# A change to a kernel

A Trainium2 kernel in raw Bass. Each change is traced through the code before it is run; then its result is given, and at the end why.

## The inputs

From the reference program:

~~~python
D_MODEL = 1024
BATCH = 1
SEQ = 512
DEPTH = 2
DEC_BATCH = 8
DEC_SEQ = 1
PAST_LEN = 1024
PAGE_SIZE = 128
ROPE_THETA = 10000.0
LN_EPS = 1e-5
NEG_INF = -1e30
ALPHA = (2 * DEPTH) ** 0.25
BETA = (8 * DEPTH) ** -0.25
N_EVEN = (DEPTH + 1) // 2
N_ODD = DEPTH // 2
WINDOW = 128
SWA_HEADS = 8
SWA_KV_HEADS = 2
SWA_HEAD_DIM = 64
SWA_GROUP = SWA_HEADS // SWA_KV_HEADS
RET_HEADS = 8
RET_DK = 64
RET_DV = 64
RET_CHUNK = 128
SWA_Q_W = SWA_HEADS * SWA_HEAD_DIM
SWA_KV_W = SWA_KV_HEADS * SWA_HEAD_DIM
RET_QK_W = RET_HEADS * RET_DK
RET_V_W = RET_HEADS * RET_DV
EVEN_SPLITS = (SWA_Q_W, SWA_KV_W, SWA_KV_W, RET_QK_W, RET_QK_W, RET_V_W, RET_V_W)
EVEN_IN_W = SWA_Q_W + 2 * SWA_KV_W + 2 * RET_QK_W + 2 * RET_V_W
EVEN_OUT_W = SWA_Q_W + RET_V_W
MLA_HEADS = 8
MLA_Q_RANK = 256
MLA_KV_RANK = 128
MLA_NOPE = 64
MLA_ROPE = 32
MLA_V = 64
MLA_IN_W = MLA_Q_RANK + MLA_KV_RANK + MLA_ROPE
MLA_ROW_W = MLA_KV_RANK + MLA_ROPE
Q_BLOCK = 128
N_MEM = 256
MEM_HEADS = 4
MOE_TOP_K = 2
~~~

The reference program's inputs, by name, type and shape:

~~~text
x_prompt: float32 [1, 512, 1024]
x_sample: float32 [8, 1, 1024]
mem_prompt: float32 [1, 256, 1024]
cache_swa_k: float32 [1, 8, 128, 2, 64]
cache_swa_v: float32 [1, 8, 128, 2, 64]
state_ret: float32 [1, 8, 8, 64, 64]
cache_mla: float32 [1, 80, 128, 160]
page_table: int32 [8, 8]
cache_mem_k: float32 [2, 8, 256, 4, 64]
cache_mem_v: float32 [2, 8, 256, 4, 64]
w_in_even: float32 [1, 1024, 2816]
swa_sink: float32 [1, 8]
ret_gn_g: float32 [1, 512]
ret_gn_b: float32 [1, 512]
w_out_even: float32 [1, 1024, 1024]
w_in_odd: float32 [1, 1024, 416]
mla_q_norm: float32 [1, 256]
mla_kv_norm: float32 [1, 128]
w_uq: float32 [1, 256, 768]
w_uk: float32 [1, 128, 8, 64]
w_uv: float32 [1, 128, 8, 64]
w_out_odd: float32 [1, 512, 1024]
w_mem_q: float32 [2, 1024, 256]
w_mem_k: float32 [2, 1024, 256]
w_mem_v: float32 [2, 1024, 256]
w_mem_o: float32 [2, 256, 1024]
moe_w_group: float32 [2, 1024, 4]
moe_b_group: float32 [2, 4]
moe_w_router: float32 [2, 1024, 16]
moe_b_router: float32 [2, 16]
moe_w_in: float32 [2, 16, 1024, 512]
moe_w_out: float32 [2, 16, 256, 1024]
ln_g: float32 [2, 3, 1024]
ln_b: float32 [2, 3, 1024]
~~~

## The kernel

This version passes the check below. Parts that the changes do not touch are left out, as marked.

~~~python
from contextlib import ExitStack
import numpy as np
import concourse.bass as bass
from concourse import mybir
F32 = mybir.dt.float32
I32 = mybir.dt.int32
U32 = mybir.dt.uint32
ALU = mybir.AluOpType
ACT = mybir.ActivationFunctionType
AX = mybir.AxisListType
P = 128
D = 1024
KD = D // P
SEQ = 512
DB = 8
T = SEQ + DB
HALF = T // 2
NT = 5
ROWS = [128, 128, 128, 128, 8]
# ... lines 20 to 27 left out
ROW_W = 160
# ... lines 29 to 38 left out
def tile_cols(t):
    return slice(t * P, t * P + ROWS[t])
# ... lines 41 to 87 left out
    before = np.arange(NE)[None, :] < np.arange(NE)[:, None]
# ... lines 89 to 97 left out
SWA_BLOCKS = [(n, 4 * kv, 4, 128 if n == 0 else 256) for n in range(4) for kv in range(2)]
MEM_BLOCKS = [(n, 0, 4, 256) for n in range(4)]
MLA_BLOCKS = [(n, h, 2, 128 * (n + 1)) for n in range(4) for h in range(0, 8, 2)]
def pipelined(first, second, third, n):
    out = [(first, 0)] + ([(first, 1)] if n > 1 else [])
    for i in range(n):
        out.append((second, i))
        if i + 2 < n:
# ... lines 106 to 111 stand in the diff
def expert_order():
    out = [("X", 0), ("X", 1), ("H", 0)]
    for e in range(NE):
        out += [("X", e + 2)] if e + 2 < NE else []
# ... lines 116 to 121 stand in the diff
    jobs += [("memT", m) for m in range(2)]
# ... lines 123 to 138 stand in the diff
            for t in range(NT):
                jobs += [("oin", t)] + ([("oinT", t - 1)] if t else [])
# ... lines 141 to 144 left out
            for t in range(NT):
                jobs += ([("qrope", t)] if t else []) + ([("qrT", t - 1)] if t else [])
            jobs += [("qrT", 4)]
# ... lines 148 to 159 stand in the diff
        if l == 0:
            jobs += [("xT", 2, t) for t in range(NT)]
    return jobs
def decoder_step(nc, io, outs):
    (y_prompt, y_sample, swa_k_p, swa_v_p, ret_p, mla_p, mem_k_p, mem_v_p,
     swa_k_s, swa_v_s, ret_s, mla_s) = outs
# ... lines 166 to 168 left out
    W = []
# ... lines 170 to 176 left out
    for i, last in enumerate(ein_last):
# ... lines 178 to 206 left out
    for n, (name, src, shape, last) in enumerate(W):
        slots = range(SLOTS + EXTRA_SLOTS if name[0] in ("wi", "wo") else SLOTS)
        slot = min(slots, key=lambda q: J[W[held[q][-1]][3]] if q in held else -1)
        before = held.setdefault(slot, [])
# ... lines 211 to 214 left out
    with ExitStack() as ctx:
# ... lines 216 to 222 left out
        xT = sb("xT", [P, KD, T])
        oT = xT
        ident = sb("ident", [P, P])
# ... lines 226 to 237 left out
        lnb = sb("lnb", [P, 2, D])
# ... lines 239 to 243 left out
        pbuf = sb("pbuf", [P, 2, 1024])
# ... lines 245 to 254 left out
        rstd = sb("rstd", [P, 2, 1])
# ... lines 256 to 258 left out
        def part(*dims, at0=None):
            n = int(np.prod(dims))
            o = at[0] if at0 is None else at0
            if at0 is None:
                at[0] += n
                assert at[0] <= ARENA, at[0]
            v = arena[:, o:o + n]
            names = "abcde"[:len(dims)]
            if len(dims) > 1:
                v = v.rearrange("p (" + " ".join(names) + ") -> p " + " ".join(names),
                                **{c: d for c, d in zip(names, dims)})
            return v
        qaT = part(4, T)
        kaD = part(2, T)
        qrT = part(4, T)
        krT = part(4, T)
        v_tok = part(NT, 640)
# ... lines 276 to 282 left out
        S = part(4, 64)
# ... lines 284 to 287 left out
        Kw = part(8, P)
        Vw = part(8, P)
        ka_tok = part(P)
        ks_tok = part(512)
        sTs = part(64)
# ... lines 293 to 298 stand in the diff
        at[0] = 0
        qmT = part(2, T)
# ... lines 301 to 364 left out
        names = ["x_loaded", "mem_loaded", "const_in", "ident_in", "router_in", "sink_in", "gn_in", "cache_in",
                 "state_in", "newk_in", "kc_in", "vc_in", "odd_in", "ptab_in", "pages_in", "ln_in", "stored",
                 "mk_stored", "var_ready", "rstd_ready", "x_ready", "ln_norm", "swapped", "rope_done", "negmax_ready", "probs_ready",
# ... lines 368 to 374 stand in the diff
        slot_landed = [sem(f"slot_landed{i}") for i in range(SLOTS + EXTRA_SLOTS)]
# ... lines 376 to 379 left out
        n_stored = [0]
        def pair(key):
            return PS[:, J[key] % 4, :]
        def full(eng, key):
            n = J[key]
            eng.wait_ge(pair_full[n % 4], n // 4 + 1)
        def free(ins, key):
            ins.then_inc(pair_free[J[key] % 4], 1)
        def taken(eng, key):
            n = J[key]
            eng.wait_ge(pair_free[n % 4], n // 4 + 1)
        def wview(name):
            n = WI[name]
            shape, slot = W[n][2], PLACE[n][0]
            size = int(np.prod(shape))
            at_ = ARENA - (SLOTS + EXTRA_SLOTS - slot) * PIECE
            v = ring[:, slot, 0:size] if slot < SLOTS else arena[:, at_:at_ + size]
            if len(shape) == 2:
                v = v.rearrange("p (a b) -> p a b", a=shape[0])
            return v
        def landed(eng, name):
            n = WI[name]
            eng.wait_ge(slot_landed[PLACE[n][0]], 16 * (PLACE[n][1] + 1))
# ... lines 403 to 418 left out
        def att_key(kind, step, i):
            return ("mem" + step, int(kind[3]), i) if kind.startswith("mem") else (kind + step, i)
# ... lines 421 to 423 left out
        def _(sp):
            def load(dst, src, signal):
                sp.dma_start(dst, src).then_inc(s[signal], 16)
# ... lines 427 to 432 left out
            def load_piece(n):
# ... lines 434 to 439 left out
                sp.dma_start(wview(name), src).then_inc(slot_landed[slot], 16)
# ... lines 441 to 473 left out
        def _(pool):
# ... lines 475 to 477 left out
            def store(dst, src):
                pool.dma_start(dst, src).then_inc(s["stored"], 16)
                n_stored[0] += 1
# ... lines 481 to 484 left out
            def power(v):
                n_rstd[0] += 1
                pool.wait_ge(s["var_ready"], n_rstd[0])
                pool.tensor_tensor(v, v, small[0:v.shape[0], 36:36 + v.shape[1]], ALU.pow).then_inc(s["rstd_ready"], 1)
            def powers(i):
                for t in range(NT):
                    power(rstd[0:ROWS[t], t % 2, 0:1])
# ... lines 492 to 502 left out
            def dispatch(l):
                for t in range(NT):
                    pool.wait_ge(s["ln_norm"], NT * (3 * l + 1) + t + 1)
                    pool.dma_start(x_rows[t * P:t * P + ROWS[t], :], x[0:ROWS[t], t, :]).then_inc(s["x_out"], 16)
                pool.wait_ge(s["x_out"], 16 * NT * (l + 1))
# ... lines 508 to 553 left out
            for l in range(DEPTH):
# ... lines 555 to 558 left out
                pool.wait_ge(s["stored"], 16 * n_stored[0])
# ... lines 560 to 583 left out
            for n in range(1, 4):
                if n > 1:
                    full(pool, ("retO", n - 1))
                pool.tensor_tensor(qd, qrT[:, :, tile_cols(n)], qdec[:, :, :], ALU.mult).then_inc(s["qd_ready"], 1)
# ... lines 588 to 592 left out
            for j in range(4):
                if j:
# ... lines 595 to 609 stand in the diff
                    load(kvg[:, :], io["mla_kv_norm"][0].partition_broadcast(P), "odd_in")
                    pool.dma_start(qg[:, :], io["mla_q_norm"][0].rearrange("(k p) -> p k", p=P),
                                   allow_slow_non_contiguous=True).then_inc(s["odd_in"], 16)
                    for t in range(NT):
                        power(rms[0:ROWS[t], t % 2, 2:4])
                        pool.wait_ge(s["oin_ready"], t + 1)
                        dst = mla_p[0, 0, t * P:t * P + P] if t < 4 else mla_s[0].rearrange("b s r -> (b s) r")
# ... lines 617 to 624 stand in the diff
# ... lines 625 to 636 left out
            for t in range(NT):
                r = ROWS[t]
                pool.wait_ge(s["ln_norm"], NT * 5 + t + 1)
                pool.tensor_tensor(x[0:r, t, :], x[0:r, t, :], lnb[0:r, 1, :], ALU.add).then_inc(s["x_ready"], 1)
# ... lines 641 to 643 left out
            pool.wait_ge(s["stored"], 16 * n_stored[0])
        @block.tensor
        def _(pe):
            def open_(key):
                n = J[key]
                if n >= 4:
                    pe.wait_ge(pair_free[n % 4], n // 4)
                return PS[:, n % 4, :]
            def close(mm, key):
                mm.then_inc(pair_full[J[key] % 4], 1)
# ... lines 654 to 664 left out
            def by_feature(key, lhs, rhs, nk, out_rows=slice(0, P), start=True, last=True):
                o = pair(key)
                for k in range(nk):
                    for h in range(2):
# ... lines 669 to 675 stand in the diff
                    key = att_key(kind, "S", i)
                    o = open_(key)
                    close(score(i, o, blocks[i]), key)
                def step_t(i):
                    key = att_key(kind, "T", i)
                    o = open_(key)
                    g, w = blocks[i][2:]
                    pe.wait_ge(s["probs_ready"], base + i + 1)
                    b = pbuf[:, (base + i) % 2, :].rearrange("p (g w) -> p g w", g=g)
                    for c in range(w // P):
                        for h in range(g):
                            col = (c * g + h) * P
                            mm = pe.transpose(o[:, col:col + P], b[:, h, c * P:c * P + P], ident[:, :])
                    close(mm, key)
                def step_o(i):
                    key = att_key(kind, "O", i)
                    o = open_(key)
                    taken(pe, att_key(kind, "T", i))
                    g, w = blocks[i][2:]
                    v = pT[:, (base + i) % 2, :].rearrange("p (c g q) -> p c g q", g=g, q=P)
                    close(apply(i, o, blocks[i], v), key)
# ... lines 697 to 702 stand in the diff
# ... lines 703 to 736 left out
            def tokens(key, name, tiles, cols):
                o = open_(key)
                landed(pe, name)
                w = wview(name)
                width = cols.stop - cols.start
                for n, t in enumerate(tiles):
                    for k in range(KD):
                        mm = pe.matmul(o[0:ROWS[t], n * width:n * width + width], xT[:, k, tile_cols(t)], w[:, k, cols],
                                       start=(k == 0), stop=(k == KD - 1))
                close(mm, key)
            def chunks(what, i, j):
                name = ("ein", i + j // 2)
                chunk((what, j), name, plain(name, j % 2))
            for j in range(4):
                chunks("qa", 0, j)
# ... lines 752 to 765 stand in the diff
            for kv in range(2):
                pe.transpose(o[:, 64 * kv:64 * kv + 64], kaD[0:64, kv, 384:512], ident[0:64, 0:64])
# ... lines 768 to 779 left out
            def swa_apply(i, o, blk, v):
                n, h0, g, w = blk
                t0 = max(n - 1, 0)
                for b in range(2):
                    for c in range(w // P):
# ... lines 785 to 806 stand in the diff
                for c in range(chunks):
                    mm = pe.transpose(o[0:count, c * P:c * P + P], src[:, c, :], ident[:, :])
                close(mm, key)
            def from_rows(key, src, count, chunks):
                o = open_(key)
                n_rows[0] += 1
                pe.wait_ge(s["row_probs"], n_rows[0])
                for c in range(chunks):
# ... lines 815 to 833 stand in the diff
                key = ("retG", n)
                o = open_(key)
                r = ROWS[n]
                pe.wait_ge(s["gated_ready"], n + 1)
                for j in range(4):
                    mm = pe.transpose(o[:, j * r:j * r + r], o_t[0:r, n % 2, j * P:j * P + P], ident[0:r, 0:r])
                close(mm, key)
            for n in range(4):
# ... lines 842 to 874 left out
# ... lines 875 to 925 stand in the diff
# ... lines 926 to 946 left out
                pe.wait_ge(s["kc_in"], 16 * DB * (l + 1))
                pe.wait_ge(s["q_wide_ready"], l + 1)
                scores = pair(("msS", l))
                for key in (("kcT", l, 0), ("kcT", l, 1), ("msS", l), ("kcT", l, 2), ("kcT", l, 3), None):
# ... lines 951 to 963 left out
                    for g in (2 * bank, 2 * bank + 1):
                        taken(pe, ("kcT", l, g))
                        for bb in range(2):
                            b = 2 * g + bb
                            r0 = 32 * (b % 4)
                            for hc in range(2):
                                mm = pe.matmul(scores[r0:r0 + 32, 512 * bank:512 * bank + 256], q_wide[:, hc, b, :],
                                               KcT[:, g % 2, bb, hc, :], start=(hc == 0), stop=(hc == 1),
# ... lines 972 to 977 stand in the diff
                pe.wait_ge(s["row_probs"], n_rows[0])
                for bank in range(2):
                    for c in range(2):
# ... lines 981 to 986 stand in the diff
                pe.wait_ge(s["vc_in"], 16 * DB * (l + 1))
                for b in range(DB):
                    for h in range(4):
                        for c in range(2):
                            mm = pe.matmul(o[64 * (h % 2):64 * (h % 2) + 64, 8 * (h // 2) + b:8 * (h // 2) + b + 1],
# ... lines 992 to 998 stand in the diff
# ... lines 999 to 1085 left out
            def latent_attention():
# ... lines 1087 to 1162 left out
                                       start=False, stop=True, **({"tile_position": (b, 0)} if b == 96 else {}))
# ... lines 1164 to 1177 left out
                wide = lambda r0: {"tile_position": (0, 96)} if r0 == 96 else {}
# ... lines 1179 to 1243 left out
                for j in range(4):
                    key = ("uv", j)
                    open_(key)
                    for q in range(2):
                        h = 2 * j + q
# ... lines 1249 to 1262 stand in the diff
            experts(1)
        CHUNKS = [(("qa", j), qaT[:, j, :]) for j in range(4)] + [(("ka", j), kaD[:, j, :]) for j in range(2)]
# ... lines 1265 to 1275 left out
        def gate_views(i, m):
            o = pair(("g", i, m))
            if m == 0:
                return g_s[:, 0:4, 256 * i:256 * i + 256], o.rearrange("p (t n) -> p t n", t=4)
            return g_s[0:8, 4, 256 * i:256 * i + 256], o[0:8, 0:256]
        @block.scalar
        def _(act):
            def copy(dst, src):
                return act.activation(dst, src, ACT.Copy)
            def take(key, dst, src):
                full(act, key)
                free(copy(dst, src(pair(key)) if callable(src) else src), key)
# ... lines 1288 to 1299 left out
                    take(("xT", i, t), xT[:, :, tile_cols(t)], lambda o: o[:, 0:KD * r].rearrange("p (k q) -> p k q", k=KD))
# ... lines 1301 to 1312 left out
            def swap(i):
                key = CHUNKS[i][0]
                full(act, key)
                if i >= 2:
                    act.wait_ge(s["rope_done"], i - 1)
                for q in range(4):
                    a, b = 32 * q, 32 * (q ^ 1)
                    ins = copy(halves(swapb[a:a + 32, i % 2, :]), halves(pair(key)[b:b + 32, :]))
                ins.then_inc(s["swapped"], 1)
            for i in range(6):
                swap(i)
            key = ("va",)
# ... lines 1325 to 1346 stand in the diff
                    n = base + i
# ... lines 1348 to 1356 left out
                def outputs(i):
                    n, h0, g, w = blocks[i]
                    cols = g * w
                    take(att_key(kind, "T", i), pT[:, (base + i) % 2, 0:cols], lambda o: o[:, 0:cols])
# ... lines 1361 to 1366 stand in the diff
                exps(0)
# ... lines 1368 to 1373 stand in the diff
                n_rows[0] += 1
                act.wait_ge(s["row_neg"], n_rows[0])
                if sink:
# ... lines 1377 to 1392 stand in the diff
            for n in range(3):
                take_gated(n)
            full(act, ("skT",))
# ... lines 1396 to 1405 stand in the diff
                    q = 64 * (h % 2)
                    ins = copy(q_wide[q:q + 64, h // 2, :, h], qmT[q:q + 64, h // 2, 512:520])
                ins.then_inc(s["q_wide_ready"], 1)
# ... lines 1409 to 1419 left out
            def experts(l):
# ... lines 1421 to 1465 left out
                for t in range(NT):
# ... lines 1467 to 1469 left out
                    act.activation(v, v, ACT.Copy, scale=rs[0:r, 8, t:t + 1]).then_inc(s["y_scaled"], 1)
            def latent_attention():
# ... lines 1472 to 1482 left out
                for t in range(NT):
# ... lines 1484 to 1486 left out
                    if t:
                        act.wait_ge(s["sq_done"], t)
                    act.activation(scratch[0:r, 0:256], pair(key)[0:r, 0:256], ACT.Square, accum_out=rms[0:r, t % 2, 0:1])
                    act.activation(scratch[0:r, 256:384], pair(key)[0:r, 256:384], ACT.Square,
                                   accum_out=rms[0:r, t % 2, 1:2]).then_inc(s["sq_done"], 1)
# ... lines 1492 to 1499 left out
                    take(("qrT", t), qrT2[:, :, tile_cols(t)], lambda o: o[:, 0:256].rearrange("p (c q) -> p c q", c=2))
                taken(act, ("ql", 6))
                taken(act, ("ql", 7))
                act.wait_ge(s["qrS_zero"], 1)
# ... lines 1504 to 1549 left out
        def _(dve):
            steps = [0]
            def link(ins):
                ins.then_inc(s["vec_step"], 1)
# ... lines 1554 to 1576 stand in the diff
                    n = base + i
# ... lines 1578 to 1608 left out
                for i in range(len(blocks)):
# ... lines 1610 to 1615 stand in the diff
                full(dve, key)
# ... lines 1617 to 1621 left out
                link(dve.scalar_tensor_tensor(c(25), c(24), SCALE["swa"], sinkr[:, :], ALU.mult, ALU.max))
# ... lines 1623 to 1628 left out
            def memory_rows_softmax(l):
# ... lines 1630 to 1635 left out
                for i in range(2):
# ... lines 1637 to 1644 stand in the diff
# ... lines 1645 to 1695 left out
            for n in range(4):
# ... lines 1697 to 1700 left out
# ... lines 1701 to 1707 stand in the diff
                for q in (0, 64):
# ... lines 1709 to 1715 stand in the diff
# ... lines 1716 to 1725 left out
                    else:
                        n = NT * (i // 3) + t + 1
                        dve.wait_ge(s["y_scaled"], n)
                        y1, y2 = (y_of[0:r, c, t, :] for c in range(2))
                        link(dve.scalar_tensor_tensor(y1, y2, rs[0:r, 9, t:t + 1], y1, ALU.mult, ALU.add))
                        dve.scalar_tensor_tensor(xt, xt, ALPHA, y1, ALU.mult, ALU.add).then_inc(s["combined"], 1)
                        dve.wait_ge(s["combined"], n)
# ... lines 1733 to 1736 left out
                def normalise(t, n):
# ... lines 1738 to 1741 left out
                    if i == 3 * DEPTH - 1:
                        link(ins)
# ... lines 1744 to 1754 stand in the diff
# ... lines 1755 to 1877 left out
            def latent_attention():
# ... lines 1879 to 1916 left out
                        dve.tensor_tensor(q, q, u, ALU.add).then_inc(s["qrtok_ready"], 1)
# ... lines 1918 to 1921 left out
                def take(key, dst, src):
                    full(dve, key)
                    free(dve.tensor_copy(dst, src), key)
# ... lines 1925 to 1934 left out
                for i in range(2):
                    own = small[:, OWN + 8 * i:OWN + 8 * i + 8]
                    ins = dve.tensor_tensor(srow[i][:, 1024:1032], pair(key)[:, 512 * i:512 * i + 8], own, ALU.add)
# ... lines 1938 to 2012 left out
~~~

## The check

Each version is built for the chip and then run in the instruction-level simulator with its race detector on. The run must end, and the outputs must be finite and agree with the reference within bounds. A version can fail by a data race, a semaphore race, a deadlock, NaN or inf, wrong values, a read of memory that it has not written, or a refusal by the build. The simulator fills memory that was never written with NaN and refuses most reads of bytes that still belong to an earlier tile.

## Change 1, to the kernel above

~~~diff
--- before.py
+++ after.py
@@ -106,6 +106,12 @@
             out.append((first, i + 2))
         out.append((third, i))
     return out
+SWA_WEAVE = [[("qr", 1)], [("qr", 2)], [("qr", 3)], [("kr", 0)], [("kr", 1)], [("kr", 2)], [("kr", 3)],
+             [("vr", 0, 0), ("vr", 0, 1)], []]
+SWA_SAMPLE = [("kwT",), ("vr", 1, 0), ("vr", 1, 1), ("swS",), ("g", 0, 0), ("swR",), ("g", 0, 1), ("g", 1, 0), ("swT",),
+              ("swO",), ("g", 1, 1)]
+RET_SAMPLE = [("skT",), ("retG", 3), ("y", 0, 0), ("sU", 0), ("sU", 1), ("y", 0, 1), ("sU", 2), ("sU", 3), ("y", 0, 2),
+              ("sO",), ("sOt",), ("y", 0, 3), ("retG", 4), ("y", 0, 4)]
 PAGE_ORDER = [("pcT", 0), ("pcT", 1), ("pS", 0), ("row", 0), ("pcT", 2), ("row", 1), ("pcT", 3), ("row", 2), ("pcT", 4),
               ("row", 3), ("pcT", 5), ("pS", 1), ("row", 4), ("pcT", 6), ("row", 5), ("pT", 0), ("pcT", 7), ("row", 6),
               ("row", 7), ("pTn", 0), ("pO", 0), ("pT", 1), ("pTn", 1), ("pO", 1), ("pOt",)]
@@ -116,6 +122,15 @@
         out += [("H", e + 1)] if e + 1 < NE else []
         out += [("Y", e)]
     return out
+def woven(order, between):
+    out = []
+    for step, i in order:
+        out.append(("swa" + step, i))
+        if (step, i) == ("S", 1):
+            out += between[0]
+        elif step == "O":
+            out += between[i + 1]
+    return out
 def psum_jobs():
     jobs = []
     jobs += [("xT", -1, t) for t in range(NT)]
@@ -123,16 +138,14 @@
     for l in range(DEPTH):
         jobs += [("mkv", l, m) for m in range(2)] + [("mkT", l)]
     jobs += [("qa", j) for j in range(4)] + [("ka", 0), ("ka", 1), ("va",)]
-    jobs += [("qr", j) for j in range(4)] + [("kr", j) for j in range(4)]
-    jobs += [(w, i, m) for w in ("vr", "g") for i in range(2) for m in range(2)]
-    jobs += [("kaTok",)]
-    jobs += [("swa" + s, i) for s, i in pipelined("S", "T", "O", len(SWA_BLOCKS))]
-    jobs += [("kwT",), ("swS",), ("swR",), ("swT",), ("swO",)]
+    jobs += [("kaTok",), ("qr", 0)]
+    jobs += woven(pipelined("S", "T", "O", len(SWA_BLOCKS)), SWA_WEAVE)
+    jobs += SWA_SAMPLE
     for n in range(4):
         jobs += [("retS", n), ("retK", n), ("retO", n), ("retU", n)]
         if n:
             jobs += [("retG", n - 1)]
-    jobs += [("skT",), ("retG", 3)] + [("sU", j) for j in range(4)] + [("sO",), ("sOt",), ("retG", 4)]
+    jobs += RET_SAMPLE
     for l in range(DEPTH):
         if l == 1:
             jobs += [("ukT",)]
@@ -148,12 +161,14 @@
             jobs += [("mla" + s, i) for s, i in pipelined("S", "T", "O", len(MLA_BLOCKS))]
             jobs += [("pkT", 0), ("pkT", 1), ("pN",)] + [key for key in PAGE_ORDER if key[0] != "row"]
             jobs += [("uv", j) for j in range(4)]
-        jobs += [("y", 3 * l, t) for t in range(NT)]
+        if l:
+            jobs += [("y", 3 * l, t) for t in range(NT)]
         jobs += [("xT", 3 * l, t) for t in range(NT)]
         jobs += [("mq", l, j) for j in range(2)]
         jobs += [("mem" + s, l, i) for s, i in pipelined("S", "T", "O", len(MEM_BLOCKS))]
-        jobs += [("kcT", l, 0), ("kcT", l, 1), ("msS", l), ("kcT", l, 2), ("kcT", l, 3), ("msT", l), ("msO", l)]
-        jobs += [("y", 3 * l + 1, t) for t in range(NT)]
+        jobs += [("kcT", l, 0), ("kcT", l, 1), ("msS", l), ("kcT", l, 2), ("kcT", l, 3)]
+        y = [("y", 3 * l + 1, t) for t in range(NT)]
+        jobs += y[0:2] + [("msT", l)] + y[2:3] + [("msO", l)] + y[3:5]
         jobs += [("xT", 3 * l + 1, 0), ("xT", 3 * l + 1, 1), ("rt", l)] + [("xT", 3 * l + 1, t) for t in range(2, NT)]
         jobs += [("rank", l), ("table", l)]
         jobs += [("moe" + s, l, e) for s, e in expert_order()]
@@ -293,6 +308,8 @@
         sRs = part(P)
         pTs_sw = part(64)
         soT = part(4, 8)
+        o_swa = (lnb[:, :, 512:1024], part(2, 512))
+        o_swa_s = part(4, 8)
         qas = part(4, 8)
         Ss = pT[:, :, :].rearrange("p a (b c) -> p (a b c)", b=2).rearrange("p (b j e) -> p b j e", b=8, j=4)
         memT = part(KD, 256, at0=0)
@@ -368,7 +385,7 @@
                  "vec_step", "act_step", "pool_step", "g_exp", "qd_ready", "vm_ready", "gated_ready",
                  "row_neg", "row_exp", "row_probs", "router_neg", "router_exp", "moe_exp",
                  "moe_done", "picks_ready", "places_ready", "route_in", "no_rows", "lnc_in",
-                 "x_out", "q_wide_zero", "q_wide_ready", "y_scaled", "combined", "sq_done", "qrS_zero", "oin_ready", "qrtok_ready"]
+                 "x_out", "q_wide_zero", "q_wide_ready", "states_out", "y_scaled", "combined", "sq_done", "qrS_zero", "oin_ready", "qrtok_ready"]
         s = {n: sem(n) for n in names}
         pair_full = [sem(f"pair_full{i}") for i in range(4)]
         pair_free = [sem(f"pair_free{i}") for i in range(4)]
@@ -595,15 +612,14 @@
                     full(pool, ("sU", j - 1))
                 pool.tensor_tensor(vmk[0:8, :, :], v_tok[0:8, 4, 128 + j * P:256 + j * P].unsqueeze(1).to_broadcast([8, 8, P]),
                                    small[0:8, 24:32].unsqueeze(2).to_broadcast([8, 8, P]), ALU.mult).then_inc(s["vm_ready"], 1)
+            pool.wait_ge(s["stored"], 16 * n_stored[0])
+            power(rstd[0:ROWS[0], 0, 0:1])
+            power(rstd[0:ROWS[1], 1, 0:1])
             power(st[0:8, 16:24])
-            taken(pool, ("retU", 3))
-            for par in range(2):
-                store(ret_p[0, 0].rearrange("(j t) k e -> t k j e", t=2)[par], S[par * 64:par * 64 + 64, :, :])
-            taken(pool, ("sU", 3))
-            for par in range(2):
-                for b in range(DB):
-                    store(ret_s[0, b].rearrange("(j t) k e -> t k j e", t=2)[par], Ss[par * 64:par * 64 + 64, b, :, :])
+            for t in range(2, NT):
+                power(rstd[0:ROWS[t], t % 2, 0:1])
             pool.wait_ge(s["gated_ready"], 5)
+            full(pool, ("y", 0, 4))
             load_ln(0)
             for l in range(DEPTH):
                 if l == 1:
@@ -617,8 +633,10 @@
                         store(dst, rows[0:ROWS[t], t, :])
                     full(pool, ("pkT", 1))
                     load_ln(3)
-                pool.wait_ge(s["stored"], 16 * n_stored[0])
-                powers(3 * l)
+                    pool.wait_ge(s["stored"], 16 * n_stored[0])
+                    powers(3 * l)
+                else:
+                    pool.wait_ge(s["states_out"], 16 * 2 * (DB + 1))
                 for b in range(DB):
                     for dst, name, sg in ((Kc, "cache_mem_k", "kc_in"), (Vc, "cache_mem_v", "vc_in")):
                         load(dst[:, b, :, :], io[name][l, b].rearrange("(c p) h d -> p c (h d)", p=P), sg)
@@ -669,7 +687,7 @@
                         mm = pe.matmul(o[out_rows, 512 * h:512 * h + HALF], lhs(k), rhs(k)[:, HALF * h:HALF * h + HALF],
                                        start=(k == 0), stop=(k == nk - 1))
                 return mm
-            def attention(kind, score, apply):
+            def attention(kind, score, apply, between=lambda n: None):
                 blocks = BLOCKS[kind]
                 base = A0[kind]
                 def step_s(i):
@@ -697,6 +715,10 @@
                 steps = {"S": step_s, "T": step_t, "O": step_o}
                 for st_, i in pipelined("S", "T", "O", len(blocks)):
                     steps[st_](i)
+                    if (st_, i) == ("S", 1):
+                        between(0)
+                    elif st_ == "O":
+                        between(i + 1)
             pe.wait_ge(s["ident_in"], 16)
             transpose_x(-1)
             mem_tok = arena[:, 2048:4096].rearrange("p (a b) -> p a b", a=2)
@@ -752,14 +774,12 @@
             for kv in range(2):
                 chunk(("ka", kv), ("ka",), plain(("ka",), kv))
             tokens(("va",), ("va",), range(NT), slice(0, P))
-            for what, i in (("qr", 3), ("kr", 5)):
-                for j in range(4):
-                    chunks(what, i, j)
-            for c, what in enumerate(("vr", "g")):
-                for i in range(2):
-                    name = ("ein", 7 + 2 * c + i)
-                    tokens((what, i, 0), name, range(4), slice(0, 256))
-                    tokens((what, i, 1), name, range(4, 5), slice(0, 256))
+            def project(key):
+                if key[0] in ("qr", "kr"):
+                    chunks(key[0], 3 if key[0] == "qr" else 5, key[1])
+                else:
+                    name = ("ein", 7 + 2 * ("vr", "g").index(key[0]) + key[1])
+                    tokens(key, name, range(4) if key[2] == 0 else range(4, 5), slice(0, 256))
             key = ("kaTok",)
             o = open_(key)
             pe.wait_ge(s["rope_done"], 6)
@@ -785,22 +805,28 @@
                         mm = pe.matmul(o[64 * b:64 * b + 64, 0:256], v_tok[:, t0 + c, 16 * h0:16 * h0 + 64],
                                        v[:, c, 2 * b:2 * b + 2, :], start=(c == 0), stop=(c == w // P - 1))
                 return mm
-            attention("swa", swa_score, swa_apply)
+            def between(n):
+                for key in SWA_WEAVE[n]:
+                    project(key)
+            project(("qr", 0))
+            attention("swa", swa_score, swa_apply, between)
             pe.wait_ge(s["cache_in"], 32)
             pe.wait_ge(s["newk_in"], 16 * 16)
-            key = ("kwT",)
-            o = open_(key)
-            for b in range(DB):
-                mm = pe.transpose(o[:, b * P:b * P + P], Kw[:, b, :], ident[:, :])
-            close(mm, key)
-            key = ("swS",)
-            o = open_(key)
-            taken(pe, ("kwT",))
-            for kv in range(2):
+            def window_keys():
+                key = ("kwT",)
+                o = open_(key)
                 for b in range(DB):
-                    mm = pe.matmul(o[:, 512 * kv + 4 * b:512 * kv + 4 * b + 4], pbuf[64 * kv:64 * kv + 64, 0, b * P:b * P + P],
-                                   qas[64 * kv:64 * kv + 64, :, b], start=True, stop=True)
-            close(mm, key)
+                    mm = pe.transpose(o[:, b * P:b * P + P], Kw[:, b, :], ident[:, :])
+                close(mm, key)
+            def window_scores():
+                key = ("swS",)
+                o = open_(key)
+                taken(pe, ("kwT",))
+                for kv in range(2):
+                    for b in range(DB):
+                        mm = pe.matmul(o[:, 512 * kv + 4 * b:512 * kv + 4 * b + 4], pbuf[64 * kv:64 * kv + 64, 0, b * P:b * P + P],
+                                       qas[64 * kv:64 * kv + 64, :, b], start=True, stop=True)
+                close(mm, key)
             n_rows = [0]
             def to_rows(key, src, count, chunks):
                 o = open_(key)
@@ -815,19 +841,27 @@
                     mm = pe.transpose(o[:, c * count:c * count + count], src[0:count, c * P:c * P + P],
                                       ident[0:count, 0:count])
                 close(mm, key)
-            taken(pe, ("swS",))
-            to_rows(("swR",), sTs.unsqueeze(1), 64, 1)
-            from_rows(("swT",), sRs, 64, 1)
-            key = ("swO",)
-            o = open_(key)
-            taken(pe, ("swT",))
-            for kv in range(2):
-                for b in range(DB):
-                    for h in range(2):
-                        c0 = 8 * b + 4 * kv + h
-                        mm = pe.matmul(o[64 * h:64 * h + 64, 16 * kv + b:16 * kv + b + 9:8],
-                                       Vw[:, b, 64 * kv:64 * kv + 64], pTs_sw[:, c0:c0 + 3:2], start=True, stop=True)
-            close(mm, key)
+            def window_rows():
+                taken(pe, ("swS",))
+                to_rows(("swR",), sTs.unsqueeze(1), 64, 1)
+            def window_outputs():
+                key = ("swO",)
+                o = open_(key)
+                taken(pe, ("swT",))
+                for kv in range(2):
+                    for b in range(DB):
+                        for h in range(2):
+                            c0 = 8 * b + 4 * kv + h
+                            mm = pe.matmul(o[64 * h:64 * h + 64, 16 * kv + b:16 * kv + b + 9:8],
+                                           Vw[:, b, 64 * kv:64 * kv + 64], pTs_sw[:, c0:c0 + 3:2], start=True, stop=True)
+                close(mm, key)
+            steps = {"kwT": window_keys, "swS": window_scores, "swR": window_rows,
+                     "swT": lambda: from_rows(("swT",), sRs, 64, 1), "swO": window_outputs}
+            for key in SWA_SAMPLE:
+                if key[0] in steps:
+                    steps[key[0]]()
+                else:
+                    project(key)
             pe.wait_ge(s["rope_done"], 14)
             taken(pe, ("vr", 1, 1))
             def ret_gated(n):
@@ -875,51 +909,60 @@
                 close(mm, key)
                 if n:
                     ret_gated(n - 1)
-            key = ("skT",)
-            o = open_(key)
-            for c in range(4):
-                mm = pe.transpose(o[0:8, c * P:c * P + P], krT[:, c, 512:520], ident[:, :])
-            close(mm, key)
-            ret_gated(3)
-            taken(pe, ("skT",))
-            for j in range(4):
+            def sample_keys():
+                key = ("skT",)
+                o = open_(key)
+                for c in range(4):
+                    mm = pe.transpose(o[0:8, c * P:c * P + P], krT[:, c, 512:520], ident[:, :])
+                close(mm, key)
+            def state_update(j):
                 key = ("sU", j)
                 o = open_(key)
+                taken(pe, ("skT",))
                 pe.wait_ge(s["vm_ready"], j + 1)
                 for h in range(2):
                     mm = pe.matmul(o[:, 512 * h:512 * h + 512], ks_tok[0:8, j * P:j * P + P],
                                    vmk[0:8, 4 * h:4 * h + 4, :], start=True, stop=True)
                 close(mm, key)
-            key = ("sO",)
-            o = open_(key)
-            taken(pe, ("sU", 3))
-            for b in range(DB):
-                for h in range(8):
-                    q, c = 64 * (h % 2), h // 2
-                    mm = pe.matmul(o[q:q + 64, c * 8 + b:c * 8 + b + 1], Ss[q:q + 64, b, c, :],
-                                   qrT[q:q + 64, c, 512 + b:513 + b], start=True, stop=True)
-            close(mm, key)
-            key = ("sOt",)
-            o = open_(key)
-            taken(pe, ("sO",))
-            for c in range(4):
-                mm = pe.transpose(o[0:8, c * P:c * P + P], soT[:, c, :], ident[:, :])
-            close(mm, key)
-            ret_gated(4)
-            def out_proj(i, pieces, last):
+            def state_output():
+                key = ("sO",)
+                o = open_(key)
+                taken(pe, ("sU", 3))
+                for b in range(DB):
+                    for h in range(8):
+                        q, c = 64 * (h % 2), h // 2
+                        mm = pe.matmul(o[q:q + 64, c * 8 + b:c * 8 + b + 1], Ss[q:q + 64, b, c, :],
+                                       qrT[q:q + 64, c, 512 + b:513 + b], start=True, stop=True)
+                close(mm, key)
+            def state_output_back():
+                key = ("sOt",)
+                o = open_(key)
+                taken(pe, ("sO",))
+                for c in range(4):
+                    mm = pe.transpose(o[0:8, c * P:c * P + P], soT[:, c, :], ident[:, :])
+                close(mm, key)
+            def out_part(i, k, t):
+                if i or k >= 4:
+                    return oT[:, k, tile_cols(t)]
+                return o_swa[k // 2][:, k % 2, tile_cols(t)] if t < 4 else o_swa_s[:, k, :]
+            def out_proj(i, t, pieces, last):
                 taken(pe, last)
-                for t in range(NT):
-                    key = ("y", i, t)
-                    o = open_(key)
-                    for h in range(2):
-                        for n, name in enumerate(pieces):
-                            landed(pe, name)
-                            w = wview(name)
-                            for k in range(2):
-                                mm = pe.matmul(o[0:ROWS[t], 512 * h:512 * h + 512], oT[:, 2 * n + k, tile_cols(t)],
-                                               w[:, k, 512 * h:512 * h + 512], start=(n == 0 and k == 0),
-                                               stop=(n == len(pieces) - 1 and k == 1))
-                    close(mm, key)
+                key = ("y", i, t)
+                o = open_(key)
+                for h in range(2):
+                    for n, name in enumerate(pieces):
+                        landed(pe, name)
+                        w = wview(name)
+                        for k in range(2):
+                            mm = pe.matmul(o[0:ROWS[t], 512 * h:512 * h + 512], out_part(i, 2 * n + k, t),
+                                           w[:, k, 512 * h:512 * h + 512], start=(n == 0 and k == 0),
+                                           stop=(n == len(pieces) - 1 and k == 1))
+                close(mm, key)
+            even_pieces = [("out", 0, i) for i in range(4)]
+            steps = {"skT": sample_keys, "retG": ret_gated, "sU": state_update, "sO": state_output, "sOt": state_output_back,
+                     "y": lambda i, t: out_proj(0, t, even_pieces, ("retG", 3 if t < 4 else 4))}
+            for key in RET_SAMPLE:
+                steps[key[0]](*key[1:])
             def cross_attention(l):
                 taken(pe, ("xT", 3 * l, 4))
                 for j in range(2):
@@ -972,6 +1015,9 @@
                                                **({"tile_position": (0, 96)} if r0 == 96 else {}))
                         if g == 3:
                             close(mm, ("msS", l))
+                out_piece = [("mo", l)]
+                for t in range(2):
+                    out_proj(3 * l + 1, t, out_piece, att_key(f"mem{l}", "O", len(MEM_BLOCKS) - 1))
                 key = ("msT", l)
                 o = open_(key)
                 n_rows[0] += 1
@@ -981,6 +1027,7 @@
                         col = (2 * bank + c) * P
                         mm = pe.transpose(o[:, col:col + P], sRm[:, bank, c * P:c * P + P], ident[:, :])
                 close(mm, key)
+                out_proj(3 * l + 1, 2, out_piece, att_key(f"mem{l}", "O", len(MEM_BLOCKS) - 1))
                 key = ("msO", l)
                 o = open_(key)
                 taken(pe, ("msT", l))
@@ -992,7 +1039,8 @@
                                            Vc[:, b, c, 64 * h:64 * h + 64], pTm[:, b // 4, c, 32 * (b % 4) + h:32 * (b % 4) + h + 1],
                                            start=(c == 0), stop=(c == 1))
                 close(mm, key)
-                out_proj(3 * l + 1, [("mo", l)], ("msO", l))
+                for t in range(3, NT):
+                    out_proj(3 * l + 1, t, out_piece, ("msO", l))
             def router_logits(l):
                 key = ("rt", l)
                 def tile(t):
@@ -1249,14 +1297,14 @@
                         mm = by_feature(key, lambda k: wview(("uv",))[:, 64 * h:64 * h + 64], lambda k: ctxT[:, h, :], 1,
                                         out_rows=slice(64 * q, 64 * q + 64))
                     close(mm, key)
-            out_proj(0, [("out", 0, i) for i in range(4)], ("retG", 4))
             transpose_x(0)
             cross_attention(0)
             transpose_x(1, router_logits(0))
             experts(0)
             transpose_x(2)
             latent_attention()
-            out_proj(3, [("out", 1, i) for i in range(2)], ("uv", 3))
+            for t in range(NT):
+                out_proj(3, t, [("out", 1, i) for i in range(2)], ("uv", 3))
             transpose_x(3)
             cross_attention(1)
             transpose_x(4, router_logits(1))
@@ -1325,22 +1373,30 @@
             full(act, key)
             copy(v_tok[:, 0:4, 0:P], pair(key)[:, 0:512].rearrange("p (t n) -> p t n", t=4))
             free(copy(v_tok[0:8, 4, 0:P], pair(key)[0:8, 512:640]), key)
-            for i in range(6, 14):
-                swap(i)
-            for i in range(2):
-                take(("vr", i, 0), v_tok[:, 0:4, P + 256 * i:P + 256 * i + 256], lambda o: o.rearrange("p (t n) -> p t n", t=4))
-                take(("vr", i, 1), v_tok[0:8, 4, P + 256 * i:P + 256 * i + 256], lambda o: o[0:8, 0:256])
-            for i in range(2):
-                for m in range(2):
-                    key = ("g", i, m)
+            def take_projected(key):
+                if key[0] == "qr":
+                    swap(6 + key[1])
+                elif key[0] == "kr":
+                    swap(10 + key[1])
+                elif key[0] == "vr":
+                    i = key[1]
+                    if key[2] == 0:
+                        take(key, v_tok[:, 0:4, P + 256 * i:P + 256 * i + 256], lambda o: o.rearrange("p (t n) -> p t n", t=4))
+                    else:
+                        take(key, v_tok[0:8, 4, P + 256 * i:P + 256 * i + 256], lambda o: o[0:8, 0:256])
+                else:
                     full(act, key)
-                    g, o = gate_views(i, m)
+                    g, o = gate_views(*key[1:])
                     act.activation(g, o, ACT.Exp, scale=-1.0).then_inc(s["g_exp"], 1)
+            def between(n):
+                for key in SWA_WEAVE[n]:
+                    take_projected(key)
             key = ("kaTok",)
             full(act, key)
             copy(ka_tok[:, :], pair(key)[:, 0:P])
             free(copy(sRs[0:8, :], pair(key)[0:8, P:2 * P]), key)
-            def attention(kind):
+            take_projected(("qr", 0))
+            def attention(kind, between=lambda n: None):
                 base = A0[kind]
                 blocks = BLOCKS[kind]
                 def exps(i):
@@ -1361,6 +1417,9 @@
                     if kind == "mla":
                         take(att_key(kind, "O", i), ctxT[:, h0:h0 + g, tile_cols(n)],
                              lambda o: o[:, 0:g * P].rearrange("p (g q) -> p g q", g=g))
+                    elif kind == "swa":
+                        take(att_key(kind, "O", i), o_swa[h0 // 4][:, :, tile_cols(n)],
+                             lambda o: o[:, 0:256].rearrange("p (c q) -> p c q", c=2))
                     else:
                         take(att_key(kind, "O", i), oT[:, h0 // 2:h0 // 2 + 2, tile_cols(n)],
                              lambda o: o[:, 0:256].rearrange("p (c q) -> p c q", c=2))
@@ -1368,6 +1427,7 @@
                 for i in range(len(blocks)):
                     if i + 1 < len(blocks):
                         exps(i + 1)
+                    between(i)
                     outputs(i)
             n_rows = [0]
             def row_exps(dst, count, w, scale, sink):
@@ -1377,16 +1437,23 @@
                     act.activation(st[0:count, 27:28], st[0:count, 27:28], ACT.Exp)
                 act.activation(dst[0:count, 0:w], dst[0:count, 0:w], ACT.Exp, bias=st[0:count, 26:27], scale=scale,
                                accum_out=st[0:count, 28:29]).then_inc(s["row_exp"], 1)
-            attention("swa")
+            attention("swa", between)
             for kv in range(2):
                 for h in range(2):
                     copy(qas[64 * kv:64 * kv + 64, h::2, :], qaT[64 * h:64 * h + 64, 2 * kv:2 * kv + 2, 512:520])
-            take(("kwT",), pbuf[:, 0, :], lambda o: o)
-            take(("swS",), sTs.rearrange("p (b k h) -> p k b h", b=8, k=2),
-                 lambda o: o.rearrange("p (k n) -> p k n", k=2)[:, :, 0:32].rearrange("p k (b h) -> p k b h", b=8))
-            row_exps(sRs, 64, P, 0.125, True)
-            take(("swT",), pTs_sw, lambda o: o[:, 0:64])
-            take(("swO",), oT[:, 0:4, 512:520], lambda o: o[:, 0:32].rearrange("p (c b) -> p c b", c=4))
+            for key in SWA_SAMPLE:
+                if key[0] in ("vr", "g"):
+                    take_projected(key)
+                elif key == ("kwT",):
+                    take(key, pbuf[:, 0, :], lambda o: o)
+                elif key == ("swS",):
+                    take(key, sTs.rearrange("p (b k h) -> p k b h", b=8, k=2),
+                         lambda o: o.rearrange("p (k n) -> p k n", k=2)[:, :, 0:32].rearrange("p k (b h) -> p k b h", b=8))
+                elif key == ("swT",):
+                    row_exps(sRs, 64, P, 0.125, True)
+                    take(key, pTs_sw, lambda o: o[:, 0:64])
+                elif key == ("swO",):
+                    take(key, o_swa_s, lambda o: o[:, 0:32].rearrange("p (c b) -> p c b", c=4))
             def take_gated(n):
                 r = ROWS[n]
                 take(("retG", n), oT[:, 4:8, tile_cols(n)], lambda o: o[:, 0:4 * r].rearrange("p (c q) -> p c q", c=4))
@@ -1396,10 +1463,18 @@
             free(act.activation(ks_tok[0:8, :], pair(("skT",))[0:8, 0:512], ACT.Copy, scale=0.125), ("skT",))
             take_gated(3)
             take(("sO",), soT, lambda o: o[:, 0:32].rearrange("p (c b) -> p c b", c=4))
+            taken(act, ("sU", 3))
+            for par in range(2):
+                for b in range(DB):
+                    act.dma_start(ret_s[0, b].rearrange("(j t) k e -> t k j e", t=2)[par],
+                                  Ss[par * 64:par * 64 + 64, b, :, :]).then_inc(s["states_out"], 16)
+                act.dma_start(ret_p[0, 0].rearrange("(j t) k e -> t k j e", t=2)[par], S[par * 64:par * 64 + 64, :, :]
+                              ).then_inc(s["states_out"], 16)
             take_gated(4)
             def cross_attention(l):
                 for j in range(2):
                     take(("mq", l, j), halves(qmT[:, j, :]), halves)
+                act.wait_ge(s["states_out"], 16 * 2 * (DB + 1))
                 attention(f"mem{l}")
                 act.wait_ge(s["q_wide_zero"], l + 1)
                 for h in range(4):
@@ -1554,23 +1629,27 @@
                 steps[0] += 1
                 dve.wait_ge(s["vec_step"], steps[0])
             dve.wait_ge(s["const_in"], 16 * 7)
-            for i, (key, dst) in enumerate(CHUNKS):
-                if i == 6:
-                    pass
+            def rotate_chunk(i):
+                key, dst = CHUNKS[i]
                 full(dve, key)
                 dve.wait_ge(s["swapped"], i + 1)
                 d = halves(dst)
                 free(dve.tensor_tensor(d, halves(pair(key)), halves(cosf[:, :]), ALU.mult), key)
                 link(dve.tensor_tensor(swapb[:, i % 2, :], swapb[:, i % 2, :], sinf[:, :], ALU.mult))
                 dve.tensor_tensor(dst, dst, swapb[:, i % 2, :], ALU.add).then_inc(s["rope_done"], 1)
-            for i in range(2):
-                for m in range(2):
-                    g, o = gate_views(i, m)
-                    dve.wait_ge(s["g_exp"], 2 * i + m + 1)
-                    link(dve.tensor_scalar(g, g, 1.0, None, ALU.add))
-                    link(dve.reciprocal(g, g))
-                    free(dve.tensor_tensor(g, o, g, ALU.mult), ("g", i, m))
-            def attention(kind):
+            def gate(i, m):
+                g, o = gate_views(i, m)
+                dve.wait_ge(s["g_exp"], 2 * i + m + 1)
+                link(dve.tensor_scalar(g, g, 1.0, None, ALU.add))
+                link(dve.reciprocal(g, g))
+                free(dve.tensor_tensor(g, o, g, ALU.mult), ("g", i, m))
+            def between(n):
+                for key in SWA_WEAVE[n]:
+                    if key[0] in ("qr", "kr"):
+                        rotate_chunk((6 if key[0] == "qr" else 10) + key[1])
+            for i in range(7):
+                rotate_chunk(i)
+            def attention(kind, between=lambda n: None):
                 base = A0[kind]
                 blocks = BLOCKS[kind]
                 def maxima(i):
@@ -1610,6 +1689,7 @@
                     if i + 1 < len(blocks):
                         maxima(i + 1)
                     scale(i)
+                    between(i)
             n_rows = [0]
             def window_rows_softmax():
                 key = ("swR",)
@@ -1637,8 +1717,11 @@
                     ins = dve.tensor_scalar(sRm[:, i, :], sRm[:, i, :], st[:, 30 + i:31 + i], None, ALU.mult)
                 ins.then_inc(s["row_probs"], 1)
             dve.wait_ge(s["sink_in"], 32)
-            attention("swa")
+            attention("swa", between)
+            gate(0, 0)
             window_rows_softmax()
+            for i, m in ((0, 1), (1, 0), (1, 1)):
+                gate(i, m)
             n_rstd = [0]
             def variance(ins):
                 ins.then_inc(s["var_ready"], 1)
@@ -1701,7 +1784,7 @@
                 new_state(n)
             gated(3)
             dve.wait_ge(s["state_in"], 16 * 16)
-            for j in range(4):
+            def new_sample_state(j):
                 key = ("sU", j)
                 full(dve, key)
                 u = pair(key).rearrange("p (b e) -> p b e", b=DB)
@@ -1709,7 +1792,6 @@
                     ins = dve.scalar_tensor_tensor(Ss[q:q + 64, :, j, :], Ss[q:q + 64, :, j, :], small[q:q + 64, 12 + j:13 + j],
                                                    u[q:q + 64, :, q:q + 64], ALU.mult, ALU.add)
                 free(ins, key)
-            gated(4)
             def norm(i):
                 def stats(t):
                     r = ROWS[t]
@@ -1744,11 +1826,19 @@
                         dve.wait_ge(s["ln_in"], 32 * (i + 1))
                         ins = dve.tensor_tensor(xt, xt, lnb[0:r, 0, :], ALU.mult)
                     ins.then_inc(s["ln_norm"], 1)
+                if i == 0:
+                    for j in range(2):
+                        new_sample_state(j)
                 n = stats(0)
+                if i == 0:
+                    for j in range(2, 4):
+                        new_sample_state(j)
                 for t in range(NT):
                     more = stats(t + 1) if t + 1 < NT else None
                     normalise(t, n)
                     n = more
+                    if i == 0 and t == 0:
+                        gated(4)
             def first_max(out, m, v, tmp):
                 mb = m.unsqueeze(2).to_broadcast([P, NT, 4])
                 io4 = small[:, 32:36].unsqueeze(1).to_broadcast([P, NT, 4])
~~~

### Trace

1. Hunks in order.
- New lists `SWA_WEAVE`, `SWA_SAMPLE`, `RET_SAMPLE`; `woven()` builds the swa job order.
- `psum_jobs`: qr/kr/vr/g, `y 0` and `y 3l+1` move, so `J` and pair numbers `J % 4` change.
- New `o_swa` (lnb half plus 1024 arena floats), `o_swa_s`; semaphore `states_out`.
- Pool: `power` order changes, state stores removed, `full(pool, ("y",0,4))`, `states_out` wait.
- PE: `between`, `project`, step dictionaries, `out_part`, per-tile `out_proj`.
- ACT: `take_projected`, outputs into `o_swa`, state stores, `states_out` wait.
- DVE: `rotate_chunk`, `gate`, `new_sample_state` and `gated(4)` moved into `norm(0)`.

2. Does PE follow `J`? `woven` adds `between[0]` after S1 and `between[i+1]` after O_i; PE calls `between` at the same points. `SWA_WEAVE` has 9 entries for 8 blocks. Sequence: kaTok, qr0, S0, S1, qr1, T0, S2, O0, qr2, T1, S3, O1, qr3, ..., kr3 after O5, T6, O6, vr00, vr01, T7, O7. The cross-attention order y0, y1, msT, y2, msO, y3, y4 also matches the code.

3. Can the weave deadlock? `open_` waits on the job four back. T0 needs qr0 freed by `rotate_chunk(6)`, which precedes DVE attention, and `probs_ready` 1. qr2 needs qr1 freed: ACT runs exps(1), swap(7), outputs(0); DVE runs maxima(1), scale(0), rotate(7). S2 needs S0, O0 needs S1; both are consumed before those points. DVE maxima(2) needs S2, issued before qr2. At the end, vr00 needs O5, vr01 needs kr3 (ACT `between(6)`, DVE after scale(6)), T7 needs T6, O7 needs O6. ACT `between(7)` takes vr00 and vr01 before outputs(7), and PE issues both before T7. No cycle.

4. Rope counts. Swaps and rotations still run 6, 7, ..., 13, so `rope_done >= i - 1`, `swapped >= i + 1` and `rope_done >= 14` keep their meaning.

5. `SWA_SAMPLE` on three engines. ACT order: kwT, vr10, vr11, swS, g00, g01, g10, row_exps, swT, swO, g11. DVE order: gate00, swR softmax, gate01, gate10, gate11. swT waits `row_probs` and the pair of g00, both early on DVE. swO needs swR freed; g11 needs g01, freed after the softmax, which needs `row_exp`, issued after Exp g10, whose matmul needs swS taken. `g_exp` counts 1 to 4 match `2*i + m + 1`. Live.

6. `oT = xT`: do writes overtake projection reads? The swa outputs no longer touch xT. The first write is `take_gated(0)` after `full(retG 0)`, a PE job after g11; matmuls complete in program order per the Trainium skill, "TensorE: Matmul & The Clock Gate". Tile 4's take follows its own full likewise.

7. `o_swa[0]` is `lnb[:, :, 512:1024]`, shape [P, 2, 512]; tile columns reach 511. ACT writes it for `h0 // 4 = 0`, and `out_part` reads `k // 2 = 0`, matching old chunks `h0 // 2 : h0 // 2 + 2`. The old position of `load_ln(0)` shows no earlier load is needed. The reload waits `full(pool, ("y",0,4))`, after all reads by y0..y3. `o_swa_s` is written by the swO take, read at y4; `taken(pe, retG 4)` is a later ACT increment. The arena grows 1056 floats; `ARENA` is left out, so the total cannot be formed.

8. Are `full` and `taken` thresholds with `>=` still right? `full(pool, y04)` passing late stays valid. `taken(pe, retG 3)` at y03 is long met.

9. `RET_SAMPLE` liveness. Jobs: skT, G3, y0, U0, U1, y1, U2, U3, y2, sO, sOt, y3, G4, y4. DVE: gated(3), U0, U1, stats(0), U2, U3, stats(1), normalise(0), gated(4), stats(2). U1 needs skT, y1 needs G3, U2 needs y0 (stats(0)), U3 needs U0, y2 needs U1, sO needs y1 (stats(1)), sOt needs U2, y3 needs U3. gated(4) needs sOt, which needs y1 freed and ACT's sO take; fine so far. G4 needs y2 freed, by stats(2), after gated(4), which does not need G4. y4 needs sO. No PSUM cycle.

10. Pool's `power` order. DVE variance order is stats(0), stats(1), gated(4), stats(2..4); Pool does rstd0, rstd1, `st[0:8,16:24]`, then t = 2..4. Counts agree. Pool reaches them after the vmk loop, whose last trip waits `full(sU 2)`; U2 needs y0 freed in stats(0), which by the printed flow returns `n` and leaves the `rstd_ready` wait to normalise(0). The stats body is partly left out.

11. normalise(0) against `load_ln(0)`. `load_ln(0)` now waits `gated_ready >= 5` and y04, both downstream of gated(4), which follows normalise(0). The printed `dve.wait_ge(s["ln_in"], 32 * (i + 1))` is indented inside a branch, after `if i == 3 * DEPTH - 1: link(ins)` at the same depth. So the wait belongs to i = 5 only, and normalise(0) of i = 0 does not wait on lnb. The consumer of lnb for i = 0 lies in omitted lines. No cycle from the printed text.

12. rstd slot reuse. stats(t+1) precedes normalise(t) on the other parity; gated(4) uses `st`. stats(2) follows normalise(0), now with gated(4) between.

13. State stores. Removed waits: `taken(pool, retU 3)` and `taken(pool, sU 3)`. ACT keeps `taken(act, sU 3)`. S is last written in `new_state(3)`, earlier on DVE than the sU 3 increment. DVE's queue is FIFO and semaphore-linked through `gated(3)`'s `link` steps, whose body is left out; the sU 3 free is a later completion on that engine. U1's write to `Ss` likewise precedes. The DMAs have matching dtypes and run from ACT, a legal HWDGE queue. Count: 2 × (8 + 1) = 18 DMAs, 288 = `16 * 2 * (DB + 1)`, waited only at the full total.

14. Who overwrites S and `Ss`? `Ss` aliases pT, rewritten in ACT `outputs`, after `act.wait_ge(states_out, 288)`. But the `mq` takes write qmT before that wait: qmT is arena 0..1039, which is qaT. S lies past qaT, kaD, qrT, krT, v_tok: 2080+1040+2080+2080+3200 = 10480, so no overlap. Kc/Vc loads wait `states_out` on Pool. The extra weight slots at the arena's end move against the grown layout; their guards are left out.

15. The `stored` wait moved earlier and counts all stores issued so far; for l = 0 no printed store follows it. Final completion of the state stores is covered by Pool's wait.

16. Cross attention: y0..y2 wait on the last mem O take, which covers all four prompt tiles; y3, y4 wait msO. msT needs kcT2's predecessors only; y1 needs kcT2... corrected: order msS, kcT2, kcT3, y0, y1, msT: y0 needs kcT1, y1 needs msS freed by ACT's Exp, behind the DVE softmax's `row_neg`, msT needs kcT2, y2 kcT3, msO y0, freed by stats(0) of the following norm. Softmax precedes norm on DVE. Live.

17. Weighing. No certain fault emerged. The riskiest access is `o_swa[0]` in lnb, closed by `full(pool, ("y", 0, 4))`. Residual risks: an unguarded arena alias or the S store ordering (race), then arena space. The forecast is a pass.

Verdict before the run: it passes the check (chance of passing: 62 in 100).

### Result

The version passed the check.

## Why change 1 passed

A near version failed with a data race:

~~~text
RaceCondition: Single-core race (core 0)
WRITE(xT) without proper synchronization with prior op READ(xT) which is PE instruction #319, but this WRITE is only synchronized with PE instructions through #318.
Prior Instruction I-3115 :  PE Matmult wait:S[slot_landed4]>=32 out=[dt.float32@PS_set:[[4096, 128], [1, 260]]] in=[dt.float32@xT_set:[[4160, 128], [1, 260]], dt.float32@ring_set+8192:[[10240, 128], [1, 128]]] start_tensor_calc=True stop_tensor_calc=False tile_size=(128, 128) tile_position=(0, 0) 
[cut]
~~~

From that version to this one:

~~~diff
--- before.py
+++ after.py
@@ -309,4 +309,6 @@
         pTs_sw = part(64)
         soT = part(4, 8)
+        o_swa = (lnb[:, :, 512:1024], part(2, 512))
+        o_swa_s = part(4, 8)
         qas = part(4, 8)
         Ss = pT[:, :, :].rearrange("p a (b c) -> p (a b c)", b=2).rearrange("p (b j e) -> p b j e", b=8, j=4)
@@ -618,4 +620,5 @@
                 power(rstd[0:ROWS[t], t % 2, 0:1])
             pool.wait_ge(s["gated_ready"], 5)
+            full(pool, ("y", 0, 4))
             load_ln(0)
             for l in range(DEPTH):
@@ -939,4 +942,8 @@
                     mm = pe.transpose(o[0:8, c * P:c * P + P], soT[:, c, :], ident[:, :])
                 close(mm, key)
+            def out_part(i, k, t):
+                if i or k >= 4:
+                    return oT[:, k, tile_cols(t)]
+                return o_swa[k // 2][:, k % 2, tile_cols(t)] if t < 4 else o_swa_s[:, k, :]
             def out_proj(i, t, pieces, last):
                 taken(pe, last)
@@ -948,5 +955,5 @@
                         w = wview(name)
                         for k in range(2):
-                            mm = pe.matmul(o[0:ROWS[t], 512 * h:512 * h + 512], oT[:, 2 * n + k, tile_cols(t)],
+                            mm = pe.matmul(o[0:ROWS[t], 512 * h:512 * h + 512], out_part(i, 2 * n + k, t),
                                            w[:, k, 512 * h:512 * h + 512], start=(n == 0 and k == 0),
                                            stop=(n == len(pieces) - 1 and k == 1))
@@ -1411,4 +1418,7 @@
                         take(att_key(kind, "O", i), ctxT[:, h0:h0 + g, tile_cols(n)],
                              lambda o: o[:, 0:g * P].rearrange("p (g q) -> p g q", g=g))
+                    elif kind == "swa":
+                        take(att_key(kind, "O", i), o_swa[h0 // 4][:, :, tile_cols(n)],
+                             lambda o: o[:, 0:256].rearrange("p (c q) -> p c q", c=2))
                     else:
                         take(att_key(kind, "O", i), oT[:, h0 // 2:h0 // 2 + 2, tile_cols(n)],
@@ -1444,5 +1454,5 @@
                     take(key, pTs_sw, lambda o: o[:, 0:64])
                 elif key == ("swO",):
-                    take(key, oT[:, 0:4, 512:520], lambda o: o[:, 0:32].rearrange("p (c b) -> p c b", c=4))
+                    take(key, o_swa_s, lambda o: o[:, 0:32].rearrange("p (c b) -> p c b", c=4))
             def take_gated(n):
                 r = ROWS[n]
~~~

The weak spot is `oT = xT`. Before the change every `qr`, `kr`, `vr` and `g` projection ran ahead of `attention("swa")`, so `full(act, key)` on an O job already covered all reads of `xT`. With `SWA_WEAVE`, PE projects `("qr", 2)` straight after O0 and reads `xT` again.

The rule comes from the code and the message: a take is ordered only with PE work up to the `close` of its own job. The message shows `WRITE(xT)` synchronized through PE #318, against a read at #319: `I-3115`, with `start_tensor_calc=True` and 260 columns (`HALF`). The write is likely the take of O0 into `oT[:, 0:2, 0:128]`, and the read the first matmul of `("qr", 2)`. Such a write would replace activations that later projections still need.

The branch `elif kind == "swa"` sends these outputs to `o_swa`, and `out_part` reads them back. The first printed write to `oT` is then `take_gated(0)`, behind `("retG", 0)`, which follows `("g", 1, 1)` on PE. The Trainium skill, "TensorE: Matmul & The Clock Gate", states that matmuls finish in program order.

`o_swa_s` avoids the same clash between `("swO",)` and `("g", 1, 1)` (not run). `full(pool, ("y", 0, 4))` holds `load_ln(0)` off `o_swa[0]`; its removal is not run.

The trace in hindsight. Step 6 decided it: the swa outputs leave `xT`, and `take_gated(0)` follows the last projection. Step 17 ranked the `lnb` alias as the riskiest access, while the near run points at `oT = xT`.

Step 16 opens with two false clauses, which it corrects itself: `msT` needs `kcT2` freed, not only its predecessors, and `y1` needs `msS`, not `kcT2`.

Several steps rested on left-out lines: 7 (`ARENA`, earlier use of `lnb`), 10 and 12 (the `stats` and `normalise` bodies), 11 (the `lnb` consumer for `i = 0`), 13 (`link` steps guessed inside `gated(3)`) and 14 (guards of the extra weight slots). The run settles for the checker that the 1056 extra floats fit, that no cycle forms, and that the stores of `S` and `Ss` raise no race. It settles nothing about the chip.

To carry over. When jobs that read a buffer are moved in between attention steps, look up every alias of that buffer (here `oT = xT`) and check that each write under the other name is ordered after the last moved read, for example by a wait on the PE job that makes this read or on a later one. If the outputs are parked in a borrowed buffer, check that its next load waits for the last read of them.
